# A change to a kernel

A Trainium2 kernel in Tile. Each change is traced through the code before it is run; then its result is given, and at the end why.

## The inputs

From the reference program:

~~~python
D_MODEL = 1024
BATCH = 1
SEQ = 1024
DEPTH = 1
DEC_BATCH = 1
DEC_SEQ = 64
PAST_LEN = 128
CHUNK = 64
Q_BLOCK = 128
A_HEADS = 4
A_HEAD_DIM = 128
A_WIDTH = A_HEADS * A_HEAD_DIM
B_HEADS = 4
B_HEAD_DIM = 64
B_WIDTH = B_HEADS * B_HEAD_DIM
C_GROUPS = 4
C_GROUP_DIM = 64
C_WIDTH = C_GROUPS * C_GROUP_DIM
POOL_WINDOWS = (2, 4, 8, 16)
POOL_STATE = 15
D_MIX = A_WIDTH + B_WIDTH + C_WIDTH
SPLIT_SIZES = (A_WIDTH, A_WIDTH, A_WIDTH, A_WIDTH, B_WIDTH, B_WIDTH, B_WIDTH, B_WIDTH, C_WIDTH, C_WIDTH)
D_IN = 4 * A_WIDTH + 4 * B_WIDTH + 2 * C_WIDTH
N_MEM = 256
X_HEADS = 4
X_HEAD_DIM = D_MODEL // X_HEADS
EPS = 1e-6
kernel_name = 'hybrid_stream_encoder_step'
F32 = jnp.float32
_drawn_inputs = setup_inputs
def setup_inputs(seed: int = 0) -> dict:
    key = jax.random.key(seed)
    ks = jax.random.split(key, 24)
    def nrm(k, shape, scale=1.0):
        return jax.random.normal(k, shape, F32) * scale
    def gain(k, shape, s=0.05):
        return 1.0 + s * jax.random.normal(k, shape, F32)
    return {
        'x_prompt': nrm(ks[0], (BATCH, SEQ, D_MODEL)),
        'x_sample': nrm(ks[1], (DEC_BATCH, DEC_SEQ, D_MODEL)),
        'mem_prompt': nrm(ks[2], (BATCH, N_MEM, D_MODEL)),
        'cache_sb_k': nrm(ks[3], (DEPTH, DEC_BATCH, PAST_LEN, B_HEADS, B_HEAD_DIM)),
        'cache_sb_v': nrm(ks[4], (DEPTH, DEC_BATCH, PAST_LEN, B_HEADS, B_HEAD_DIM)),
        'state_hgrn': nrm(ks[5], (DEPTH, DEC_BATCH, A_HEADS, A_HEAD_DIM, A_HEAD_DIM), 0.3),
        'state_pool': nrm(ks[6], (DEPTH, DEC_BATCH, POOL_STATE, C_WIDTH)),
        'cache_mem_k': nrm(ks[7], (DEPTH, DEC_BATCH, N_MEM, X_HEADS, X_HEAD_DIM)),
        'cache_mem_v': nrm(ks[8], (DEPTH, DEC_BATCH, N_MEM, X_HEADS, X_HEAD_DIM)),
        'norm_mix_pre': gain(ks[9], (DEPTH, D_MODEL)),
        'norm_mix_post': gain(ks[10], (DEPTH, D_MODEL)),
        'w_in': nrm(ks[11], (DEPTH, D_MODEL, D_IN), D_MODEL ** -0.5),
        'hgrn_lb_logits': nrm(ks[12], (DEPTH, A_WIDTH), 0.5),
        'hgrn_onorm_g': gain(ks[13], (DEPTH, A_WIDTH)),
        'w_pool': nrm(ks[14], (DEPTH, C_GROUPS, C_GROUP_DIM, C_GROUP_DIM), C_GROUP_DIM ** -0.5),
        'pool_scale': gain(ks[15], (DEPTH, C_WIDTH), 0.1),
        'w_out': nrm(ks[16], (DEPTH, D_MIX, D_MODEL), D_MIX ** -0.5),
        'norm_x_pre': gain(ks[17], (DEPTH, D_MODEL)),
        'norm_x_post': gain(ks[18], (DEPTH, D_MODEL)),
        'norm_mem': gain(ks[19], (DEPTH, D_MODEL)),
        'w_xq': nrm(ks[20], (DEPTH, D_MODEL, D_MODEL), D_MODEL ** -0.5),
        'w_xk': nrm(ks[21], (DEPTH, D_MODEL, D_MODEL), D_MODEL ** -0.5),
        'w_xv': nrm(ks[22], (DEPTH, D_MODEL, D_MODEL), D_MODEL ** -0.5),
        'w_xo': nrm(ks[23], (DEPTH, D_MODEL, D_MODEL), D_MODEL ** -0.5),
    }
def setup_inputs(seed=0):
    import zlib
    import numpy as np
    out = dict(_drawn_inputs(seed))
    spreads = {}
    factors = {'cache_sb_k': 3.301, 'state_hgrn': 7.858}
    for name, (base, spread) in spreads.items():
        noise = np.random.default_rng([zlib.crc32(name.encode()), seed]).standard_normal(out[name].shape)
        drawn = base * np.exp(spread * noise) if base else spread * noise
        out[name] = __import__('jax').numpy.asarray(drawn.astype(out[name].dtype))
    for name, factor in factors.items():
        out[name] = (out[name] * factor).astype(out[name].dtype)
    return out
~~~

## The kernel

This version passes the check below. Parts that the changes do not touch are left out, as marked.

~~~python
from contextlib import ExitStack
import concourse.bass as bass
import concourse.tile as tile
from concourse import mybir
from concourse.masks import make_identity
from concourse._compat import with_exitstack
F32 = mybir.dt.float32
F32R = mybir.dt.float32r
BF16 = mybir.dt.bfloat16
AF = mybir.ActivationFunctionType
ALU = mybir.AluOpType
AX = mybir.AxisListType
P = 128
D = 1024
KT = D // P
SEQ = 1024
SMP = 64
T = SEQ + SMP
NT = 9
NMEM = 256
EPS = 1e-6
QSCALE = 128 ** -0.5
NEG = -1e30
PIECES = ((0, 3), (3, 6), (6, 8))
CHUNKS = ((0, 384), (384, 384), (768, 320))
URGENT = 1500
TABLE = {AF.Exp: 0, AF.Sigmoid: 2, AF.Ln: 5, AF.Silu: 18}
LEVELS = (64, 32, 16, 8, 4, 2)
FINE = (16, 8, 4, 2)
KEYS = SEQ + P + SMP
XT = 5
WARM = 14
COL = dict(aq=0, af=512, ai=1024, ag=1536, bq=2048, bk=2304, bv=2560, bg=2816, cu=3072, cg=3328)
def _rows(i):
    return P if i < 8 else SMP
class Sched:
    class Task:
        def __init__(self, gen, name, slack=0.0):
            self.gen, self.name, self.dep, self.wait = gen, name, {}, None
            self.slack = slack
    def __init__(self):
        self.t = dict(PE=0.0, ACT=0.0, DVE=0.0, POOL=0.0)
        self.tasks, self.cur, self.done = [], None, {}
    def op(self, eng, cost):
        d = self.cur.dep if self.cur is not None else {}
        start = max([self.t[eng]] + [v for e, v in d.items() if e != eng])
        self.t[eng] = start + cost
        d[eng] = start + cost
        return d[eng]
    def fresh(self, **dep):
        self.cur.dep = dict(dep)
    def spawn(self, gen, name, slack=0.0):
        t = Sched.Task(gen, name, slack)
        t.dep = dict(self.cur.dep) if self.cur is not None else {}
        self.tasks.insert(len(self.tasks) - 1 if self.tasks else 0, t)
    def ready(self, t):
        if t.wait is not None:
            if t.wait not in self.done:
                return None
            return max([self.done[t.wait]] + [v for e, v in t.dep.items() if e != "PE"]) + t.slack
        return max([0.0] + [v for e, v in t.dep.items() if e != "PE"]) + t.slack
# ... lines 62 to 68 left out
                    continue
                if r <= self.t["PE"]:
                    best = t
                    break
                if when is None or r < when:
                    best, when = t, r
            assert best is not None, [(t.name, t.wait) for t in self.tasks]
            if best.wait is not None:
                best.dep["EV"] = self.done[best.wait]
                best.wait = None
            self.cur = best
            try:
                best.wait = next(best.gen)
            except StopIteration:
                self.done[best.name] = max([0.0] + list(best.dep.values()))
                self.tasks.remove(best)
            self.cur = None
@with_exitstack
def hybrid_step(
    ctx: ExitStack,
    tc: tile.TileContext,
    x_prompt, x_sample, mem_prompt, cache_sb_k, cache_sb_v, state_hgrn, state_pool,
    cache_mem_k, cache_mem_v, norm_mix_pre, norm_mix_post, w_in, hgrn_onorm_g,
    w_pool, pool_scale, w_out, norm_x_pre, norm_x_post, norm_mem, w_xq, w_xk, w_xv, w_xo,
    y_prompt, y_sample, p_sb_k, p_sb_v, p_hgrn, p_pool, p_mem_k, p_mem_v,
    s_sb_k, s_sb_v, s_hgrn, s_pool,
):
    nc = tc.nc
    PE, ACT, DVE, POOL, SP = nc.tensor, nc.scalar, nc.vector, nc.gpsimd, nc.sync
    xp, xs = x_prompt[0], x_sample[0]
    def xrows(i):
        return xp[i * P:(i + 1) * P, :] if i < 8 else xs[:, :]
    def yrows(i):
        return y_prompt[0, i * P:(i + 1) * P, :] if i < 8 else y_sample[0]
    class TP:
        def __init__(self, name, side):
            self.cm = tc.tile_pool(name=name, bufs=1, side=side, reuse_waits="tile")
            self.p = self.cm.__enter__()
        def __call__(self, shape, dt, tag, bufs=1):
            return self.p.tile(shape, dt, tag=tag, name=tag, bufs=bufs)
        def close(self):
            self.cm.__exit__(None, None, None)
    const = TP("const", "left")
    keep = TP("keep", "left")
    wpool = TP("wpool", "right")
    ps = ctx.enter_context(tc.tile_pool(name="ps", bufs=1, space=bass.MemoryType.PSUM))
    dram = ctx.enter_context(tc.tile_pool(name="scratch", bufs=1, space=bass.MemoryType.DRAM))
    x1d = dram.tile([T, D], F32, name="x1d")
    mkd = dram.tile([D, NMEM], F32, name="mkd")
    mvd = dram.tile([NMEM, D], F32, name="mvd")
    sch = Sched()
    cur = {}
    def ps_mm():
        return ps.tile([P, 512], F32, tag="mm", name="mm", bufs=3)
    def ps_tp():
        return ps.tile([P, 512], F32, tag="tp", name="tp", bufs=2)
    def ps_hg():
        return ps.tile([P, 512], F32, tag="hg", name="hg", bufs=3)
    def free(ap):
        n = 1
        for d in ap.shape[1:]:
            n *= d
        return n
    def mm(out, lhsT, rhs, start, stop, cost=None):
        n, m = free(rhs), free(lhsT)
        if cost is None:
            if lhsT.dtype == F32:
                cost = 0.04 if m <= 32 and n <= 32 else max(0.125 if m <= 64 else 0.22, n / 600.0)
            else:
                cost = max(0.113 if m > 64 else 0.06, n / 2400.0 + 0.005)
        sch.op("PE", cost)
        cur['PE'] = PE.matmul(out, lhsT=lhsT, rhs=rhs, start=start, stop=stop, skip_group_check=True)
    def tr(out, in_, n):
        sch.op("PE", 0.11)
        PE.transpose(out, in_, ident[:n, :n])
    def act(out, in_, func, **kw):
        t = TABLE.get(func)
        sw = 1.3 if t is not None and t != cur.get("table") else 0.0
        if t is not None:
            cur["table"] = t
        sch.op("ACT", 0.2 + sw + free(in_) / 1200.0)
        cur['ACT'] = ACT.activation(out, in_, func, **kw)
    def tt(out, a, b, op):
        sch.op("DVE", 0.07 + free(out) / 960.0)
        cur['DVE'] = DVE.tensor_tensor(out=out, in0=a, in1=b, op=op)
    def stt(out, a, s, b, op0, op1):
        sch.op("DVE", 0.07 + free(out) / 960.0)
        DVE.scalar_tensor_tensor(out=out, in0=a, scalar=s, in1=b, op0=op0, op1=op1)
    def tsc(out, a, s, op):
        sch.op("DVE", 0.07 + free(out) / 1920.0)
        DVE.tensor_scalar(out=out, in0=a, scalar1=s, scalar2=None, op0=op)
    def copy(out, a):
        sch.op("DVE", 0.07 + free(out) / 960.0)
        DVE.tensor_copy(out, a)
    def sub(out, a, b):
        tt(out, a, b, ALU.subtract)
    def urgent():
        return tc.high_priority(offset=URGENT)
    with tc.high_priority(offset=10 * URGENT):
        ones = const([P, P], F32, "ones")
        DVE.memset(ones, 1.0)
        ident = const([P, P], F32, "ident")
        make_identity(nc, ident)
        mhalf = const([P, 4], F32, "mhalf")
        POOL.memset(mhalf, -0.5)
        identb = const([P, P], BF16, "identb")
        negmask = const([P, P], BF16, "negmask")
        DVE.memset(negmask, 0.0)
        POOL.affine_select(out=negmask, in_=negmask, pattern=[[-1, P]], compare_op=ALU.is_gt,
                           fill=NEG, base=0, channel_multiplier=1)
        cur["masks"] = (identb, negmask)
        blkmask = const([P, 4], F32, "blkmask")
        DVE.memset(blkmask, 0.0)
        for i in range(4):
            DVE.memset(blkmask[32 * i:32 * i + 32, i:i + 1], 1.0)
        invw = const([P, 2], F32, "invw")
        invcnt = const([P, 2, 16], F32, "invcnt")
        for ct in range(2):
            POOL.iota(invcnt[:, ct, :], pattern=[[1, 16]], base=1, channel_multiplier=0,
                      allow_small_or_imprecise_dtypes=True)
            for g in range(2):
                w = float(2 << (2 * ct + g))
                rs = slice(64 * g, 64 * g + 64)
                DVE.memset(invw[rs, ct:ct + 1], 1.0 / w)
    def late_constants(pool):
        wpl = pool([P, 2, P], F32, "wpl")
        DVE.memset(wpl, 0.0)
        DVE.tensor_copy(identb, ident)
        for ct in range(2):
            for g in range(2):
                rs = slice(64 * g, 64 * g + 64)
                DVE.tensor_scalar(out=invcnt[rs, ct, :], in0=invcnt[rs, ct, :], scalar1=float(2 << (2 * ct + g)),
                                  scalar2=None, op0=ALU.min)
        DVE.reciprocal(invcnt, invcnt)
        for g in range(4):
            rs = slice(64 * (g % 2), 64 * (g % 2) + 64)
            POOL.dma_start(wpl[rs, g // 2, rs], w_pool[0, g])
        onorm = const([P, 4], F32, "onorm")
        POOL.dma_start(onorm, hgrn_onorm_g)
        pscale = const([P, 2], F32, "pscale")
        POOL.dma_start(pscale, pool_scale)
        cur["hgrn"] = (blkmask, onorm)
        cur["pool"] = (invw, invcnt, wpl, pscale)
    def scan_constants(pool):
        reset = pool([P, 512], F32, "reset")
        DVE.memset(reset, 1.0)
        DVE.memset(reset.rearrange("p (c t) -> p c t", t=P)[:, :, 0:1], 0.0)
        fmask = pool([P, 6, 32], F32, "fmask")
        DVE.memset(fmask, 0.0)
        for li, b in enumerate(FINE + (1,)):
            v = fmask[0:32, li, :].rearrange("p (n two b) -> p n two b", two=2, b=b)[:, :, 1, :]
            nb = 32 // (2 * b)
            DVE.memset(v, 1.0)
            POOL.affine_select(out=v, in_=v, pattern=[[-2 * b, nb], [0, b]], compare_op=ALU.is_ge,
                               fill=0.0, base=0, channel_multiplier=1)
            POOL.affine_select(out=v, in_=v, pattern=[[2 * b, nb], [0, b]], compare_op=ALU.is_ge,
                               fill=0.0, base=b - 1, channel_multiplier=-1)
        POOL.affine_select(out=fmask[0:32, 5, :], in_=fmask[0:32, 5, :], pattern=[[-1, 32]],
                           compare_op=ALU.not_equal, fill=QSCALE, base=0, channel_multiplier=1)
        for i in range(1, 4):
            POOL.dma_start(fmask[32 * i:32 * i + 32], fmask[0:32])
        cur["hgrn"] = (reset, fmask, *cur["hgrn"])
    C = keep([P, NT, KT, P], F32, "C")
    def load_gain(pool, src, tag="gain", bufs=1):
        t = pool([P, D], F32, tag, bufs)
        SP.dma_start(t, src[0:1, :].broadcast_to([P, D]))
        return t
    def wload(src):
        raw = wpool([P, KT, P], F32, "wraw", 2)
        SP.dma_start(raw, src)
        return raw
    def split(src, hi, lo):
        act(hi, src, AF.Copy)
        sub(lo, src, hi.bitcast(F32))
    def wblock(src, offset=None):
        save, sch.cur = sch.cur, Sched.Task(None, "w")
        with tc.high_priority(offset=URGENT if offset is None else offset):
            raw = wload(src)
            hi = wpool([P, KT, P], F32R, "whi", 2)
            lo = wpool([P, KT, P], F32R, "wlo", 2)
            split(raw, hi, lo)
        dep, sch.cur = sch.cur.dep, save
        return hi, lo, dict(dep)
    def small():
        return const([P, 8], F32, "small", 8)
    def warm(n):
        t, wz = ps_mm(), ones.bitcast(BF16)
        for _ in range(n):
            sch.op("PE", 0.2)
            cur['PE'] = PE.matmul(t[:, :256], lhsT=wz[:, :P], rhs=wz, start=True, stop=True, skip_group_check=True)
    def rstd_of(ms, n, w=1, more=None):
        r = small()
        sch.op("POOL", 0.6)
        if more is None:
            POOL.tensor_scalar(out=r[:n, :w], in0=ms, scalar1=EPS, scalar2=None, op0=ALU.add)
        else:
            POOL.tensor_scalar(out=r[:n, :w], in0=ms, scalar1=more, scalar2=EPS, op0=ALU.add, op1=ALU.add)
        POOL.tensor_tensor(out=r[:n, :w], in0=r[:n, :w], in1=mhalf[:n, :w], op=ALU.pow)
        return r
    def norm_rows(src, n, gain, hn, junk=None):
        ms = small()
        act((hn if junk is None else junk)[:n], src, AF.Square, scale=D ** -0.5, accum_out=ms[:n, 0:1])
        r = rstd_of(ms[:n, 0:1], n)
        stt(hn[:n], src, r[:n, 0:1], gain[:n], ALU.mult, ALU.mult)
    def transpose_split(hn, n, half, dhi, dlo, c0):
        pt = ps_tp().rearrange("p (k t) -> p k t", t=P)
        for k in range(4):
            kk = half * 4 + k
            tr(pt[:, k, :n], hn[:n, kk * P:(kk + 1) * P], n)
        ks = slice(half * 4, half * 4 + 4)
        split(pt[:, :, :n], dhi[:, ks, c0:c0 + n], dlo[:, ks, c0:c0 + n])
    def mm3(out, ops, every=0):
        n, cnt = len(ops), 0
        for i, (ahi, alo, bhi, blo) in enumerate(ops):
            mm(out, ahi, bhi, i == 0, False)
            mm(out, ahi, blo, False, False)
            mm(out, alo, bhi, False, i == n - 1)
            cnt += 3
            if every and cnt >= every and i < n - 1:
                cnt = 0
                yield None
    def run(gen):
        for _ in gen:
            pass
    def c_parts(t0, n):
        full = n // P
        out = [(t0 // P, 0, full, P)]
        if n % P:
            out.append((t0 // P + full, full * P, 1, n % P))
        return out
    def hgrn(h, st, hp, hgc):
        yield f"v{h}"
        logf, lnk, q, V = st["logf"], st["lnk"], st["q"], st["V"]
# ... lines 302 to 306 left out
        def prep(gi):
# ... lines 308 to 310 left out
            def g(tag, bufs=1):
                return hp([P, 512], F32, tag, bufs)[:, :width]
            G = g("G", 2)
            sch.op("DVE", 0.07 + width / 480.0)
            DVE.tensor_tensor_scan(G, reset[:, :width], lf, 0.0, ALU.mult, ALU.add)
            M = g("M")
            sub(M, lk, G)
            Gc = G.rearrange("p (c t) -> p c t", t=csz)
            E = {}
# ... lines 320 to 333 left out
            qf = hp([P, 2, 512], F32, "qf")[:, :, :width]
            sch.op("POOL", 0.1 + width / 1000.0)
            POOL.tensor_copy(qf[:, 1, :], qq)
            act(qf[:, 0, :], lf, AF.Exp)
            stt(qf[:, 0, :], qf[:, 0, :], QSCALE, qq, ALU.mult, ALU.mult)
# ... lines 339 to 348 left out
        def pause(us):
            sch.cur.dep["EV"] = sch.t["PE"] + us
            yield None
        def pe1(gi):
            t0, width, csz, v0 = groups[gi]
            nch, nq = width // csz, csz // 32
            x = ctxs[gi]
            E, k, qf, qq = x["E"], x["k"], x["qf"], x["qq"]
            AT = hp([P, 4, P], F32, "AT", 1)
            for c0 in range(0, nch, 2):
                cn = min(2, nch - c0)
                pB = ps_hg()[:, :384].rearrange("p (c l t) -> p c l t", l=6, t=32)
                for c in range(cn):
                    o = (c0 + c) * csz
                    for li, b in enumerate(FINE):
                        for i in range(nq):
                            sl = slice(o + 32 * i, o + 32 * i + 32)
                            mm(pB[32 * i:32 * i + 32, c, li, :], E[b][:, sl], E[b][:, sl], True, True)
                    for i in range(nq):
                        sl = slice(o + 32 * i, o + 32 * i + 32)
                        mm(pB[32 * i:32 * i + 32, c, 4:6, :], k[:, sl], qf[:, :, sl], True, True)
                    yield from pause(0.9)
                msk = hp([P, 2, 6, 32], F32, "msk")
# ... lines 372 to 376 left out
                DVE.tensor_reduce(out=dg[:csz, :cn], in_=msk[:csz, :cn].rearrange("p c l t -> p c t l"), axis=AX.X,
                                  op=ALU.add)
                tt(AT[:csz, c0:c0 + cn, :csz].rearrange("p c (i t) -> p c i t", t=32),
                   dg[:csz, :cn].unsqueeze(2).broadcast_to([csz, cn, nq, 32]),
                   blkmask[:csz, :nq].unsqueeze(1).unsqueeze(3).broadcast_to([csz, cn, nq, 32]), ALU.mult)
            pA = ps_hg().rearrange("p (c t) -> p c t", t=P)
            for c in range(nch):
                o = c * csz
                if csz == P:
                    mm(pA[0:64, c, 64:128], E[64][:, o:o + 64], E[64][:, o + 64:o + 128], True, True)
                for s in range(0, csz, 64):
                    mm(pA[s:s + 32, c, s + 32:s + 64], E[32][:, o + s:o + s + 32], E[32][:, o + s + 32:o + s + 64],
                       True, True)
            if csz == P:
                act(AT[0:64, :nch, 64:128], pA[0:64, :nch, 64:128], AF.Copy)
            for s in range(0, csz, 64):
                act(AT[s:s + 32, :nch, s + 32:s + 64], pA[s:s + 32, :nch, s + 32:s + 64], AF.Copy)
            pk = ps_tp()
            for c in range(nch):
                tr(pk[:csz, c * P:(c + 1) * P], x["Kh"][:, c * csz:(c + 1) * csz], P)
            Kt = hp([P, 512], F32, "Kt")
            act(Kt[:csz, :nch * P], pk[:csz, :nch * P], AF.Copy)
            x["AT"], x["Kt"] = AT, Kt
        def pe2a(gi, S):
            t0, width, csz, v0 = groups[gi]
            nch = width // csz
            x = ctxs[gi]
            pS = ps_hg().rearrange("p (c t) -> p c t", t=P)
            for c in range(nch):
                mm(pS[:, c, :], x["Kt"][:csz, c * P:(c + 1) * P], V[:csz, v0 + c, :], True, True)
            x["S"] = [S]
            for c in range(nch):
                Sn = hp([P, P], F32, "S", 6)
                if S is None:
                    copy(Sn, pS[:, c, :])
                else:
                    stt(Sn, S, x["eL"][:, c:c + 1], pS[:, c, :], ALU.mult, ALU.add)
                S = Sn
                x["S"].append(S)
        def pe2b(gi):
            t0, width, csz, v0 = groups[gi]
            nch = width // csz
            x = ctxs[gi]
            AT, Qh = x["AT"], x["Qh"]
            pO = ps_hg().rearrange("p (c t) -> p c t", t=P)
            for c in range(nch):
                o, S = c * csz, x["S"][c]
                mm(pO[:csz, c, :], AT[:csz, c, :csz], V[:csz, v0 + c, :], True, S is None)
                if S is not None:
                    mm(pO[:csz, c, :], Qh[:, o:o + csz], S, False, True)
            o_sb = hp([P, 4, P], F32, "o_sb", 1)
            ms = small()
            for c in range(nch):
                act(o_sb[:csz, c, :], pO[:csz, c, :], AF.Square, scale=P ** -0.5, accum_out=ms[:csz, c:c + 1])
            r = rstd_of(ms[:csz, :nch], csz, nch)
            tt(o_sb[:csz, :nch, :], pO[:csz, :nch, :], r[:csz, :nch].unsqueeze(2).broadcast_to([csz, nch, P]),
               ALU.mult)
            x["o"] = o_sb
        def pe3(gi):
            t0, width, csz, v0 = groups[gi]
            nch = width // csz
            o_sb = ctxs[gi]["o"]
            pT = ps_tp().rearrange("p (c t) -> p c t", t=P)
            for c in range(nch):
                tr(pT[:, c, :csz], o_sb[:csz, c, :], csz)
            i0 = t0 // P
            cs = C[:, i0:i0 + nch, h, :csz]
            stt(cs, pT[:, :nch, :csz], onorm[:, h:h + 1], cs, ALU.mult, ALU.mult)
        prep(0)
        yield None
        yield from pe1(0)
        prep(1)
        yield None
        pe2a(0, None)
        yield None
        pe2b(0)
        yield from pe1(1)
        prep(2)
        yield None
        pe2a(1, ctxs[0]["S"][-1])
        yield ("ag", h)
        pe3(0)
        yield None
        pe2b(1)
        SP.dma_start(p_hgrn[0, 0, h], ctxs[1]["S"][-1])
        yield from pe1(2)
        yield None
        pe3(1)
        pe2a(2, S0)
        yield None
        pe2b(2)
        SP.dma_start(s_hgrn[0, 0, h], ctxs[2]["S"][-1])
        yield None
        pe3(2)
    def sb_all(ops, pool):
        units = []
        for pair in range(2):
            for i in range(NT):
                base, W = (0, P * (i + 1)) if i < 8 else (SEQ, P + SMP)
                nkt = (W + P - 1) // P
                lo = 0 if W <= 512 else P * (nkt // 2)
                ps_ = [(lo, W)] if lo == 0 else [(lo, W), (0, lo)]
                for pi, (s0, s1) in enumerate(ps_):
                    units.append(dict(pair=pair, i=i, base=base, s0=s0, n=s1 - s0, first=pi == 0,
                                      last=pi == len(ps_) - 1, prev=[None, None]))
        for a, b in zip(units[:-1], units[1:]):
            b["before"] = a
        def scores(u):
            (qh, ql), (kh, kl), vb, cv = ops[u["pair"]]
            i, n, nq = u["i"], u["n"], _rows(u["i"])
            u["s"], u["m"] = [], []
            zs = [ps_hg(), ps_hg()]
            qs = slice(i * P, i * P + nq)
            ks = slice(u["base"] + u["s0"], u["base"] + u["s0"] + n)
            for pi, (q, k) in enumerate(((qh, kh), (qh, kl), (ql, kh))):
                for e in range(2):
                    own = slice(64 * e, 64 * e + 64)
                    mm(zs[e][:nq, :n], q[own, qs], k[own, ks], pi == 0, pi == 2 and not u["first"])
            if u["first"]:
                for z in zs:
                    mm(z[:nq, n - nq:n], cur["masks"][0][:nq, :nq], cur["masks"][1][:nq, :nq], False, True)
            for e, z in enumerate(zs):
                s = pool([P, 512], F32, "sm", 7)
                m = pool([P, 512], F32, "sm", 7)
                act(m[:nq, :n], z[:nq, :n], AF.Sigmoid, scale=-0.125)
                act(s[:nq, :n], z[:nq, :n], AF.Sigmoid, scale=0.125)
                p = None if u["first"] else u["before"]["m"][e]
                sch.op("DVE", 0.07 + n / 480.0)
                DVE.tensor_tensor_scan(m[:nq, :n][:, ::-1], m[:nq, :n][:, ::-1], m[:nq, :n][:, ::-1],
                                       1.0 if p is None else p[:nq, 0:1], ALU.mult, ALU.min)
                if p is not None:
                    tt(s[:nq, n - 1:n], s[:nq, n - 1:n], p[:nq, 0:1], ALU.mult)
                tt(s[:nq, :n - 1], s[:nq, :n - 1], m[:nq, 1:n], ALU.mult)
                u["s"].append(s)
                u["m"].append(m)
        def weights_T(u):
            i, n, nq = u["i"], u["n"], _rows(u["i"])
            npc = (n + P - 1) // P
            u["wT"] = []
            for e in range(2):
                s = u["s"][e]
                pt = ps_tp()
                wT = pool([P, 4, P], F32, "wT", 4)
                for c in range(npc):
                    w = min(P, n - c * P)
                    tr(pt[:w, c * P:c * P + nq], s[:nq, c * P:c * P + w], nq)
                ptv = pt.rearrange("p (c t) -> p c t", t=P)
                if i < 8:
                    act(wT[:, :npc, :], ptv[:, :npc, :], AF.Copy)
                else:
                    act(wT[:, 0, :nq], ptv[:, 0, :nq], AF.Copy)
                    act(wT[:SMP, 1, :nq], ptv[:SMP, 1, :nq], AF.Copy)
                u["wT"].append(wT)
        def values(u):
            (qh, ql), (kh, kl), vb, cv = ops[u["pair"]]
            i, n, nq = u["i"], u["n"], _rows(u["i"])
            npc = (n + P - 1) // P
            po = ps_hg() if u["first"] else u["before"]["po"]
            u["po"] = po
            for c in range(npc):
                for e in range(2):
                    own = slice(64 * e, 64 * e + 64)
                    first, last = u["first"] and c == 0, u["last"] and c == npc - 1
                    if i < 8:
                        mm(po[own, :nq], vb[:, u["s0"] // P + c, own], u["wT"][e][:, c, :], first, last, 0.147)
                    elif c == 0:
                        mm(po[own, :nq], cv[:, own], u["wT"][e][:, 0, :nq], first, last, 0.1)
                    else:
                        mm(po[own, :nq], vb[:SMP, 8, own], u["wT"][e][:SMP, 1, :nq], first, last, 0.1)
            if u["last"]:
                cs = C[:, i, 4 + u["pair"], :nq]
                tt(cs, po[:, :nq], cs, ALU.mult)
                sch.done[("sb", u["pair"], i)] = sch.t["DVE"]
        nu = len(units)
        for k in range(nu + 2):
            if k < nu:
                j, c = units[k]["pair"], units[k]["i"] // 3
                if units[k]["first"] and (k == 0 or units[k]["i"] % 3 == 0 or c == 2):
                    yield f"bv{j}{c}"
                ready = dict(sch.cur.dep)
                scores(units[k])
            if 0 <= k - 2 < nu:
                values(units[k - 2])
            if 0 <= k - 1 < nu:
                weights_T(units[k - 1])
            yield None
    def proj(wb, c, hT, every=6):
        t0, n = CHUNKS[c]
        o = ps_mm()
        hhi, hlo = hT[c]
        yield from mm3(o[:, :n], [(wb[0][:, k], wb[1][:, k], hhi[:, k, :n], hlo[:, k, :n]) for k in range(KT)], every)
        cur["o"] = o
    def gate_out(o, k, t0, n):
        for (i0, off, cnt, w) in c_parts(t0, n):
            act(C[:, i0:i0 + cnt, k, :w], o[:, off:off + cnt * w].rearrange("p (i t) -> p i t", t=w), AF.Silu)
    def token_major(src, dst):
        for i0 in range(0, NT, 4):
            pt = ps_tp().rearrange("p (c t) -> p c t", t=P)
            cn = min(NT, i0 + 4) - i0
            n = _rows(i0)
            for i in range(i0, i0 + cn):
                tr(pt[:n, i - i0, :], src[:, i * P:i * P + n], P)
            act(dst[:n, i0:i0 + cn, :], pt[:n, :cn, :], AF.Copy)
    def main():
        big = TP("hT", "left")
        hT = [(big([P, KT, n], F32R, f"hhi{c}"), big([P, KT, n], F32R, f"hlo{c}")) for c, (_, n) in enumerate(CHUNKS)]
        pool = TP("start", "right")
        names = [("mk", i) for i in range(KT)] + [("cu", 0), ("cu", 1)] + [("mv", i) for i in range(KT)]
        for h in range(4):
            names += [("af", h), ("aq", h), ("ai", h), ("ag", h)]
        names += [("cg", 0), ("cg", 1), ("bg", 0), ("bg", 1)]
        names += [("bq", 0), ("bk", 0), ("bv", 0), ("bq", 1), ("bk", 1), ("bv", 1)]
        wq, first = {}, []
        def prefetch(i):
            if i < len(names):
                kind, j = names[i]
                src = w_xk[j] if kind == "mk" else w_xv[j] if kind == "mv" else w_in[COL[kind] // P + j]
                if i < 2:
                    wq[i] = [wpool([P, KT, P], F32, "wraw", 2), wpool([P, KT, P], F32R, "whi", 2),
                             wpool([P, KT, P], F32R, "wlo", 2), {}]
                    first.append(wq[i])
                    for ks in (slice(0, 4), slice(4, 8)):
                        SP.dma_start(wq[i][0][:, ks], src[:, ks])
                else:
                    wq[i] = wblock(src)
        pad = 16
# ... lines 603 to 605 left out
        tiles = [("mem", i) for i in range(2)] + [("x", i) for i in range(NT)]
        def load_tile(ti):
            if ti < len(tiles):
                kind, i = tiles[ti]
                xts[ti] = pool([P, D], F32, "xt", XT)
                n = P if kind == "mem" else _rows(i)
                SP.dma_start(xts[ti][:n], mem_prompt[0, i * P:(i + 1) * P, :] if kind == "mem" else xrows(i))
        def prep_all():
            sch.fresh()
            def mem_T(i, half):
                pt = ps_tp().rearrange("p (k t) -> p k t", t=P)
                for k in range(4):
                    kk = half * 4 + k
                    tr(pt[:, k], xts[i][:, kk * P:(kk + 1) * P], P)
                return pt
            def square(i):
                ms = small()
                act(pool([P, D], BF16, "junk", 1), xts[i], AF.Square, scale=D ** -0.5, accum_out=ms[:, 0:1])
                return ms
            def spread(ms, i, pr):
                r = rstd_of(ms[:, 0:1], P)
                dg = pool([P, P], F32, "dg", 2)
                tsc(dg, ident, r[:, 0:1], ALU.mult)
                mm(pr[:, i * P:(i + 1) * P], ones, dg, True, True)
            def scaled(pt, half, tag):
                ks = slice(half * 4, half * 4 + 4)
                xg = pool([P, tot], F32, tag, 2 if tag == "u" else 1)[:, :512].rearrange("p (k t) -> p k t", t=P)
                tt(xg, pt, gT[:, ks].unsqueeze(2).broadcast_to([P, 4, P]), ALU.mult)
                return xg
            def high(xg, i, half):
                act(mhi[:, half * 4:half * 4 + 4, i * P:(i + 1) * P], xg, AF.Copy)
            def low(xg, i, half):
                d = (slice(None), slice(half * 4, half * 4 + 4), slice(i * P, (i + 1) * P))
                sub(mlo[d], xg, mhi[d].bitcast(F32))
            wraw, whi, wlo, _ = first[0]
            def w_high(half):
                ks = slice(half * 4, half * 4 + 4)
                act(whi[:, ks], wraw[:, ks], AF.Copy)
            def w_low(half):
                ks = slice(half * 4, half * 4 + 4)
                sub(wlo[:, ks], wraw[:, ks], whi[:, ks].bitcast(F32))
            with urgent(), tc.manual_schedule(engines={PE.engine, ACT.engine, DVE.engine}):
# ... lines 648 to 650 left out
                pgs = [ps_hg(), ps_hg()]
                for hf in range(2):
                    mm(pgs[hf], ones[32:33, :], g1row[:, hf * 512:hf * 512 + 512], True, True)
                ms0 = square(0)
                x00 = scaled(pts[0], 0, "s1")
# ... lines 656 to 674 left out
            def behind():
                st = ExitStack()
                for ins in last:
                    st.enter_context(tc.issue_after(ins.ins))
                return st
# ... lines 680 to 682 left out
            with urgent(), behind():
# ... lines 684 to 690 left out
                load_tile(XT + 1)
                for hf in range(2):
                    act(g1[:, hf * 512:hf * 512 + 512], pgs[hf], AF.Copy)
            sch.done["rbm"] = max(sch.cur.dep.values())
            yield None
            for ti, (kind, i) in list(enumerate(tiles))[2:]:
                sch.fresh()
                n = _rows(i)
# ... lines 699 to 727 left out
        def pooled(j, u):
            invw, invcnt, wpl, pscale = cur["pool"]
            for (c0, dst) in ((pad + SEQ - 15, p_pool), (so + SMP - 15, s_pool)):
                SP.dma_start(dst[j * P:(j + 1) * P, :], u[:, c0:c0 + 15])
            s1 = pool([P, tot], F32, "s1", 1)
            s2 = pool([P, tot], F32, "s2", 1)
# ... lines 734 to 752 left out
            for (t0, n) in CHUNKS:
                y = ps_hg()
                mm(y[:, :n], wpl[:, j, :], b[:, t0:t0 + n], True, True)
                for (i0, off, cnt, w) in c_parts(t0, n):
                    tsc(C[:, i0:i0 + cnt, 6 + j, :w],
                        y[:, off:off + cnt * w].rearrange("p (i t) -> p i t", t=w), pscale[:, j:j + 1], ALU.mult)
        def pool_all():
            yield from pooled(0, us[0])
            yield from pooled(1, us[1])
        st, sbops = {}, {}
        wo, wdeps = [], []
        def keys_values(bi, j, wbs, q):
# ... lines 765 to 772 left out
            sbops[j] = (q, (kh, kl), vb, cv)
            rows, cs = slice(j * P, (j + 1) * P), slice(j * P, (j + 1) * P)
            for c, (t0, n) in enumerate(CHUNKS):
                n1 = min(n, SEQ - t0)
                sch.fresh(**wbs[0][2])
# ... lines 778 to 815 left out
                if j == 1:
                    b0, b1 = PIECES[c]
                    pair = [big([P, KT, n], F32R, f"{x}{c}") for x in ("hhi", "hlo")]
                    wdeps.append(load_wide(w_out, pair, range(b0, b1)))
                    wo.append((slice(b0 * P, b1 * P), *pair))
                elif c == 1:
                    prefetch(bi + 2)
                    prefetch(bi + 3)
        def load_wide(src, tiles, blocks):
            save, sch.cur = sch.cur, Sched.Task(None, "w")
            hi, lo = tiles
            for i, cb in enumerate(blocks):
                with urgent():
                    raw = wload(src[cb])
                    cs = slice(i * P, (i + 1) * P)
                    act(hi[:, :, cs], raw, AF.Copy)
                    sub(lo[:, :, cs], raw, hi[:, :, cs].bitcast(F32))
            dep, sch.cur = dict(sch.cur.dep), save
            return dep
        for bi, (kind, j) in enumerate(names):
            if (kind, j) == ("cu", 0):
                wbs = [wq.pop(bi), wq.pop(bi + 1)]
                for c, (t0, n) in enumerate(CHUNKS):
                    n1 = min(n, SEQ - t0)
                    for j in range(2):
# ... lines 841 to 860 left out
            if bi == 2:
                with cur["behind"]():
                    late_constants(pool)
                for j2 in range(2):
                    u = pool([P, tot], F32, "u", 2)
                    DVE.memset(u[:, 0:pad], 0.0)
                    DVE.memset(u[:, pad + SEQ:pad + SEQ + 1], 0.0)
                    POOL.dma_start(u[:, so - 15:so], state_pool[j2 * P:(j2 + 1) * P, :])
                    us.append(u)
            sch.fresh(**wb[2])
            yield None
            if kind in ("mk", "mv"):
# ... lines 873 to 875 left out
                if bi == 0:
                    for pi, (w, m) in enumerate(((wb[0], mhi), (wb[0], mlo), (wb[1], mhi))):
                        for k in range(KT):
                            mm(o[:, :NMEM], w[:, k], m[:, k, :], pi == 0 and k == 0, pi == 2 and k == KT - 1)
                        yield None
                else:
                    yield from mm3(o[:, :NMEM], [(wb[0][:, k], wb[1][:, k], mhi[:, k, :], mlo[:, k, :])
                                                 for k in range(KT)], 6)
                rs = slice(j * P, (j + 1) * P)
                raw = pool([P, NMEM], F32, "mraw", 2)
                yield "rbm"
                with urgent():
                    tt(raw, o[:, :NMEM], rbm, ALU.mult)
                if kind == "mk":
                    POOL.dma_start(p_mem_k[rs, :], raw)
                    POOL.dma_start(mkd[rs, :], raw)
                else:
                    def mv_out(raw, rs):
                        yield None
                        pt = ps_tp().rearrange("p (c t) -> p c t", t=P)
                        for mt in range(2):
                            tr(pt[:, mt, :], raw[:, mt * P:(mt + 1) * P], P)
                        tm = pool([P, 2, P], F32, "mtm", 2)
                        act(tm, pt[:, 0:2, :], AF.Copy)
                        POOL.dma_start(p_mem_v[0, 0].rearrange("(i p) h d -> p i (h d)", p=P)[:, :, rs], tm)
                        POOL.dma_start(mvd[:, rs].rearrange("(i p) c -> p i c", p=P), tm)
                    sch.spawn(mv_out(raw, rs), f"mv{j}")
                if (kind, j) == ("mv", KT - 1):
                    yield "prep"
# ... lines 905 to 910 left out
            if kind == "af":
                if j >= 2:
                    yield f"hgrn{j - 2}"
                L = pool([P, T], F32, "L", 2)
# ... lines 915 to 917 left out
            elif kind == "ai":
# ... lines 919 to 921 left out
                V = pool([P, NT, P], F32, "V", 1)
# ... lines 923 to 925 left out
            elif kind == "cg":
                yield f"hgrn{1 + j}"
                tg = pool([P, T], F32, "L", 2)
            for c, (t0, n) in enumerate(CHUNKS):
                sch.fresh(**wb[2])
                yield ("x", c)
# ... lines 932 to 963 left out
                def v_tm(vT, V, j):
                    yield None
                    if j >= 1:
                        yield f"hgrn{j - 1}"
                    token_major(vT, V)
# ... lines 969 to 982 left out
        def open_h2():
            pool.close()
            h2["pool"] = h2p = TP("h2T", "right")
            h2["hT"] = [(h2p([P, KT, n], F32R, f"hhi{c}"), h2p([P, KT, n], F32R, f"hlo{c}"))
                        for c, (_, n) in enumerate(CHUNKS)]
            g3 = load_gain(h2p, norm_x_pre)
            def prep_h2(hT):
                for i in range(NT):
                    n = _rows(i)
                    sch.fresh()
                    yield ("x1", i)
                    hn = wpool([P, D], F32, "wraw", 2)
                    norm_rows(C[:n, i].rearrange("p k t -> p (k t)"), n, g3, hn)
                    yield None
                    for half in range(2):
                        transpose_split(hn, n, half, hT[i // 3][0], hT[i // 3][1], (i % 3) * P)
                    if i % 3 == 2:
                        sch.done[("h2", i // 3)] = max(sch.cur.dep.values())
            sch.spawn(prep_h2(h2["hT"]), "h2", 2.0)
        def side(i, res):
            n = _rows(i)
            with urgent():
                ahi = wpool([P, KT, P], F32R, "whi", 2)
                alo = wpool([P, KT, P], F32R, "wlo", 2) if n == P else ahi[:, :, n:]
                split(C[:, i, :, :n], ahi[:, :, :n], alo)
                SP.dma_start(C[:n, i].rearrange("p k t -> p (k t)"), res)
            return ahi, alo, dict(sch.cur.dep)
        def wide(i, sd, w, wdeps, bank):
            ahi, alo, dep = sd
            pp = []
            for (cs, whi, wlo), wd in zip(w, wdeps):
# ... lines 1014 to 1021 left out
                else:
                    for k in range(KT):
                        mm(p[:, :wn], ahi[:, k], whi[:, k, :wn], k == 0, False)
                        mm(p[:, :wn], ahi[:, k], wlo[:, k, :wn], False, k == KT - 1)
                        if k % 3 == 2:
                            yield None
                pp.append((cs, p[:, :wn]))
            cur["pp"] = pp
        def wide_norm(i, pp, gain):
# ... lines 1031 to 1034 left out
            u = t if n == P else wpool([P, D], F32, "wraw", 2)
            for pi, (cs, p) in enumerate(pp):
                if n < P:
                    act(u[:n, cs], p[n:2 * n], AF.Copy)
# ... lines 1039 to 1041 left out
                tt(t[:n, cs], p[:n], gain[:n, cs], ALU.mult)
                if 0 < pi < len(pp) - 1:
                    sch.op("POOL", 0.2)
                    POOL.tensor_tensor(out=ms[:n, 0:1], in0=ms[:n, 0:1], in1=ms[:n, pi:pi + 1], op=ALU.add)
            r = rstd_of(ms[:n, 0:1], n, more=ms[:n, pi:pi + 1])
            for cs, p in pp:
# ... lines 1048 to 1072 left out
        def softmax_rows(sc, n):
            mx = small()
            sch.op("DVE", 0.07 + 256 / 960.0)
            DVE.tensor_reduce(out=mx[:n, 0:1], in_=sc, axis=AX.X, op=ALU.max, negate=True)
            e = xq([P, NMEM], F32, "e", 4)
            act(e[:n], sc, AF.Exp, bias=mx[:n, 0:1], accum_out=mx[:n, 1:2])
            sch.op("DVE", 0.07)
            DVE.reciprocal(mx[:n, 2:3], mx[:n, 1:2])
            tsc(e[:n], e[:n], mx[:n, 2:3], ALU.mult)
            return e
        def cross(h, c, qhi, qlo, qs, kv):
            t0, n = CHUNKS[c]
            n1 = min(n, SEQ - t0)
            KTh, KTl, Vh, Vl, KTs, cvm = kv
            es = []
            for i in range(n1 // P):
                sc = ps_hg()
                ts_ = slice(i * P, (i + 1) * P)
                run(mm3(sc[:, :NMEM], [(qhi[:, dt, ts_], qlo[:, dt, ts_], KTh[:, dt, :], KTl[:, dt, :])
                                       for dt in range(2)]))
                es.append((softmax_rows(sc[:, :NMEM], P), P))
            if n1 < n:
                sc = ps_hg()
                for dt in range(2):
                    mm(sc[:SMP, :NMEM], qs[:, dt, :], KTs[:, dt, :], dt == 0, dt == 1)
                es.append((softmax_rows(sc[:SMP, :NMEM], SMP), SMP))
            yield None
            pts = [ps_tp(), ps_tp()]
            for i, (e, w) in enumerate(es):
                for mt in range(2):
                    tr(pts[mt][:, i * P:i * P + w], e[:w, mt * P:(mt + 1) * P], w)
# ... lines 1104 to 1113 left out
            for dt in range(2):
                o = ps_hg()
                cs = slice(dt * P, dt * P + P)
                run(mm3(o[:, :n1], [(Vh[:, mt, cs], Vl[:, mt, cs], PTh[:, mt, :n1], PTl[:, mt, :n1])
                                    for mt in range(2)]))
                if n1 < n:
                    for mt in range(2):
                        mm(o[:, n1:n], cvm[:, mt, cs], PTs[:, mt, :], mt == 0, mt == 1)
                for (j0, off, cnt, w) in c_parts(t0, n):
                    copy(C[:, j0:j0 + cnt, 2 * h + dt, :w],
# ... lines 1124 to 1127 left out
        for h in range(4):
# ... lines 1129 to 1144 left out
            wbs = [xw.pop(2 * h), xw.pop(2 * h + 1)]
            for c, (t0, n) in enumerate(CHUNKS):
                n1 = min(n, SEQ - t0)
                qhi = xq([P, 2, 384], F32R, "qhi", 2)
# ... lines 1149 to 1163 left out
                if h == 3:
                    b0, b1 = PIECES[c]
                    pair = [h2p([P, KT, n], F32R, f"{x}{c}") for x in ("hhi", "hlo")]
                    wdeps.append(load_wide(w_xo, pair, range(b0, b1)))
                    wx.append((slice(b0 * P, b1 * P), *pair))
                if prev is not None:
                    save = dict(sch.cur.dep)
# ... lines 1171 to 1188 left out
    keep.close()
    const.close()
_INS = ['x_prompt', 'x_sample', 'mem_prompt', 'cache_sb_k', 'cache_sb_v', 'state_hgrn', 'state_pool',
        'cache_mem_k', 'cache_mem_v', 'norm_mix_pre', 'norm_mix_post', 'w_in', 'hgrn_onorm_g',
        'w_pool', 'pool_scale', 'w_out', 'norm_x_pre', 'norm_x_post', 'norm_mem', 'w_xq', 'w_xk', 'w_xv', 'w_xo']
_OUTS = [((1, 1024, 1024), 'float32'), ((1, 64, 1024), 'float32'),
# ... lines 1195 to 1213 left out
def lay_out(i, a):
    import numpy as np
    if i in (2, 8):
        a = a.T.reshape(1, 1, a.shape[1], 4, 64)
    elif i in (5, 11):
        a = a.T.reshape(1, 1, 15, 256)
    elif i == 6:
        a = a.T.reshape(1, 1, NMEM, 4, 256)
    return np.ascontiguousarray(a)
def kernel(**inputs):
# ... lines 1224 to 1227 left out
    from concourse.bass_utils import run_bass_kernel_spmd as _run
    nc = _bacc.Bacc("TRN2", target_bir_lowering=False, num_devices=1)
    arrays, args = {}, []
    for name in _INS:
        a = lay_in(name, _np.asarray(inputs[name]))
        arrays[f"in_{name}_dram"] = a
        args.append(nc.dram_tensor(f"in_{name}_dram", a.shape, _mybir.dt.from_np(a.dtype), kind="ExternalInput").ap())
    for i, (shape, dtype) in enumerate(_OUTS):
        dt = _mybir.dt.from_np(_np.dtype(dtype))
        args.append(nc.dram_tensor(f"out_{i}_dram", shape, dt, kind="ExternalOutput").ap())
    with _tile.TileContext(nc) as tc:
        hybrid_step(tc, *args)
    r = _run(nc, [arrays], core_ids=[0])
    return tuple(lay_out(i, r.results[0][f"out_{i}_dram"]) for i in range(len(_OUTS)))
~~~

## The check

Each version is built for the chip and then run in the instruction-level simulator with its race detector on. The run must end, and the outputs must be finite and agree with the reference within bounds. A version can fail by a data race, a semaphore race, a deadlock, NaN or inf, wrong values, a read of memory that it has not written, or a refusal by the build. The simulator fills memory that was never written with NaN and refuses most reads of bytes that still belong to an earlier tile. Tile gives a tile its slot at its first write; tiles of one tag take their slots in the order in which the code first writes them, while other ready work may be reordered; a deadlock over slots is found when the kernel is built. The race detector takes semaphore waits and drains, with what follows from them, as order. Queue order serves between TensorE's matmuls and transposes, except in the row-tile case below; on another engine it does not order a compute instruction's write after an earlier compute instruction's read, whatever the distance. It also counts as data races, when nothing orders them, two engines on one PSUM bank and 32-partition quadrant, reads included; two matmuls from different row tiles of one tiling mode into one bank and quadrant; and two Pool instructions in which different Q7 cores both read or both write the same 16 partitions, the cores being counted from each operand's start partition. A wait on an engine's compute instruction covers its earlier compute instructions. Most reads of SBUF or PSUM bytes last written under another tensor's name are refused, padding included.

## Change 1, to the kernel above

~~~diff
--- before.py
+++ after.py
@@ -493,8 +493,11 @@
                     own = slice(64 * e, 64 * e + 64)
                     mm(zs[e][:nq, :n], q[own, qs], k[own, ks], pi == 0, pi == 2 and not u["first"])
             if u["first"]:
-                for z in zs:
-                    mm(z[:nq, n - nq:n], cur["masks"][0][:nq, :nq], cur["masks"][1][:nq, :nq], False, True)
+                parts = ((0, 0), (1, 64), (0, 64), (1, 0)) if nq == P else ((0, 0), (1, 0))
+                for mi, (e, r) in enumerate(parts):
+                    rs = slice(r, r + 64)
+                    mm(zs[e][:nq, n - nq:n], cur["masks"][0][rs, :nq], cur["masks"][1][rs, :nq], False,
+                       mi >= len(parts) - 2)
             for e, z in enumerate(zs):
                 s = pool([P, 512], F32, "sm", 7)
                 m = pool([P, 512], F32, "sm", 7)
~~~

### Trace

1. The single hunk, in `scores(u)` under `if u["first"]:`.
- Removed: one mask matmul per score tile `z`, contracting over partitions `:nq` of `identb` (lhsT) and `negmask` (rhs), output `z[:nq, n - nq:n]`, start False, stop True.
- Added: `parts`, four (e, r) pairs for nq = 128 and two for nq = 64. Each matmul reads partitions `rs = r:r+64` of both masks and writes `zs[e][:nq, n - nq:n]`, tag "hg", start False, stop on the last two.
- No new tile, tag, pool space or semaphore.

2. Arithmetic. The old product is sum over k in 0..127 of ident[k, m] · negmask[k, j] = negmask[m, j]. Does the split give the same?
- r = 0 contributes negmask[m, j] for m < 64 and exact zeros for m ≥ 64. r = 64 contributes the reverse.
- e = 0 gets (0,0) and (0,64). e = 1 gets (1,64) and (1,0). Each tile receives both halves once.
- For i = 8, nq = 64: parts (0,0), (1,0), rs = 0:64, which equals the old `[:nq, :nq]`.
The sums match in both cases.

3. Accumulation bits. The score matmul with pi = 0 has start True and writes `zs[e][:nq, :n]`, covering columns n−nq..n.
- Unit i = 0: n = 128, columns 0:128.
- Unit i = 4: W = 640, lo = 256, n = 384, columns 256:384.
- Unit i = 7: W = 1024, lo = 512, n = 512, columns 384:512.
- Unit i = 8: n = 192, columns 128:192.
The bits are set in each, so the new matmuls add. Stop flags: mi ≥ 2 marks (0,64) and (1,0), the last write to each tile. For nq = 64, mi ≥ 0 marks both. Each group closes once.

4. Operand legality and writers. lhsT is `identb[rs, :128]`, rhs is `negmask[rs, :128]`, both bf16 in SBUF, both starting at partition 0 or 64. The output starts at PSUM partition 0. The Trainium skill, "TensorE: Matmul & The Clock Gate", says the row tile follows the operands' start partition, among 0/32/64/96, so r = 64 selects row tile 64. `DVE.tensor_copy(identb, ident)` and `DVE.memset(negmask, 0.0)` with the `affine_select` write all 128 partitions under these names. Nothing unwritten is read.

5. Neighbours on TensorE, unit i = 0, pair 0. `zs = [ps_hg(), ps_hg()]` are two live tiles, so two banks, called A (e = 0) and B (e = 1). The score matmuls take `q[own, qs]`, `k[own, ks]` with `own = slice(64 * e, 64 * e + 64)`: 64 rows, output partitions 0:128. The sequence is:
- pi = 0, 1, 2: row tile 0 → A, row tile 64 → B, three times.
- mi = 0: row tile 0 → A.
- mi = 1: row tile 64 → B.
- mi = 2: row tile 64 → A.
- mi = 3: row tile 0 → B.
In the passing code each bank saw one 64-row tile, then a 128-row matmul of a different tiling mode. Now mi = 2 writes A from row tile 64, while mi = 0 and the e = 0 score matmuls wrote A from row tile 0. All have 64 rows and 128 output partitions, so one tiling mode, and all cover quadrants 0 to 3, columns 0:128.

6. Does anything order mi = 0 before mi = 2?
- The only instruction written between them is mi = 1, a matmul into B with no wait on mi = 0.
- The check grants queue order between TensorE instructions except across row tiles, and it names no distance that excuses the pair.
- Tile gives two TensorE instructions on one bank queue order only, so no semaphore is emitted between them.
- No other engine touches A until `act(m[:nq, :n], z[:nq, :n], AF.Sigmoid, scale=-0.125)`, which follows all four, so no chain of waits links the pair.
- The Trainium skill, "PSUM — Partial Sum Buffer", says different row tiles cannot access one bank at the same time, that software must synchronise them, and that such writes raised a collision when measured.
The interleaving puts one instruction between the two writes and no order. The pair (mi = 0, mi = 2) on A is unordered, as is (mi = 1, mi = 3) on B.

7. Reach. Every first unit with i = 0..7 has nq = 128 and repeats this: 8 units × 2 pairs.
For i = 8, (1,0) writes B from row tile 0 after the e = 1 score matmuls wrote it from row tile 64. Previously this matmul also read partitions `:64`, and the passing code holds that identical instruction, so it is no new access. The finding rests on the nq = 128 units.

8. Slots and deadlock. The "hg" requests, and the readers that release them, are unchanged in number and order. No wait left with the removed loop beyond those on the masks, which the new matmuls carry. The `sch.op` costs change only the issue interleaving of tasks.

9. Weighing. Values, bits, operands and slots hold. The cross-row-tile writes into one bank and quadrant occur in the first unit of `sb_all` on any schedule, since reordering adds no wait between them. A refusal by the build is possible but has no printed line behind it. The forecast is a data race on PSUM, first on bank A between (0,0) and (0,64).

Verdict before the run: it fails with a data race (chance of passing: 7 in 100).

### Result

The version failed with a data race.

~~~text
PsumBankConflict: PSUM bank conflict (core 0): PE WRITE(hg_5247) and the earlier PE WRITE(hg_5247) both use PSUM bank 7, partitions 0-31, and nothing orders them: the earlier instruction is PE instruction #3261 and engine PE is only synchronized with PE instructions through #3238. PSUM collision: two Tensor Engine matmuls from different row tiles (stationary operands at SBUF partitions 0 and 64, tiling mode 64x128) write the same PSUM bank quadrant (partitions 0-127 and 0-127) without ordering. The PE array runs different row tiles of one tiling mode concurrently; on trn2 this is NRT error 1004 (PSUM_COLLISION) at 4 or more fp32 columns per matmul and silently wrong sums at 1-2 columns.
Prior Instruction I-5255 :  PE Matmult out=[dt.float32@hg_5247_set:[[512, 128], [1, 128]]] in=[dt.bfloat16@negmask_82_set:[[128, 64], [1, 128]], dt.bfloat16@identb_81_set:[[128, 64], [1, 128]]] start_tensor_calc=False stop_tensor_calc=False tile_size=(64, 128) tile_position=(0, 0) ldweights=False 
Current Instruction I-5257 :  PE Matmult out=[dt.float32@hg_5247_set:[[512, 128], [1, 128]]] in=[dt.bfloat16@negmask_82_set+8192:[[128, 64], [1, 128]], dt.bfloat16@identb_81_set+8192:[[128, 64], [1, 128]]] start_tensor_calc=False stop_tensor_calc=True tile_size=(64, 128) tile_position=(64, 0) ldweights=False  update:S[PE_49]+=15
~~~

## Trying a fix

Step 6 found this pair: on `hg_5247`, I-5255 at tile_position (0, 0) is mi = 0 and I-5257 at (64, 0) is mi = 2. A repair must keep every write to `zs[e]` in row tile `64 * e`, so each half of `negmask` needs its own complete 64-row pattern.

~~~diff
--- before.py
+++ after.py
@@ -176,4 +176,7 @@
         DVE.memset(negmask, 0.0)
         POOL.affine_select(out=negmask, in_=negmask, pattern=[[-1, P]], compare_op=ALU.is_gt,
+                           fill=NEG, base=-64, channel_multiplier=1)
+        DVE.memset(negmask[0:64, :], 0.0)
+        POOL.affine_select(out=negmask[0:64, :], in_=negmask[0:64, :], pattern=[[-1, P]], compare_op=ALU.is_gt,
                            fill=NEG, base=0, channel_multiplier=1)
         cur["masks"] = (identb, negmask)
@@ -494,9 +497,9 @@
                     mm(zs[e][:nq, :n], q[own, qs], k[own, ks], pi == 0, pi == 2 and not u["first"])
             if u["first"]:
-                parts = ((0, 0), (1, 64), (0, 64), (1, 0)) if nq == P else ((0, 0), (1, 0))
-                for mi, (e, r) in enumerate(parts):
-                    rs = slice(r, r + 64)
-                    mm(zs[e][:nq, n - nq:n], cur["masks"][0][rs, :nq], cur["masks"][1][rs, :nq], False,
-                       mi >= len(parts) - 2)
+                for r in range(0, nq, 64):
+                    for e, z in enumerate(zs):
+                        own = slice(64 * e, 64 * e + 64)
+                        mm(z[r:r + 64, n - nq + r:n], cur["masks"][0][own, own], cur["masks"][1][own, :nq - r],
+                           False, True)
             for e, z in enumerate(zs):
                 s = pool([P, 512], F32, "sm", 7)
~~~

Bank A now sees only row tile 0 and bank B only row tile 64, scores included, so queue order serves. Both halves of `negmask` hold NEG from column k of row k on, which reproduces the old triangle; the omitted block was zero. No tile grows. New risks are the 64x64 tiles at output partition 64, a left-out reader of the old `negmask`, and changed `sch.op` costs that reshuffle tasks. All look small. Chance of passing: 87 in 100.

The patched version passed the check.

The run confirms that the rebuilt `negmask` and the 64-row matmuls, four per first unit for nq = 128 and two for i = 8, pass together; the patched version was not run on a chip. The try's "must" is too strict: a wait between the two row tiles' writes to a bank, or the old 128-row matmul, would also be a repair. The patch cures the fault: `own` keeps every write to `zs[e]` in one row tile, with no wait added. The alternation between row tiles stays. Given up are the 128-partition outputs and the contraction over both halves of the mask. No hunk was tested alone.

## Why change 1 failed

The rule stands in the check and in the Trainium skill, "PSUM — Partial Sum Buffer": different row tiles of one tiling mode may not write one bank and quadrant unless software orders them. For nq = 128 the kernel before the change was protected because each `zs[e]` took 64-row matmuls from `own` alone, then one 128-row mask matmul, which is of another tiling mode.

The patched version also removes the second pair, (1, 64) then (1, 0), which the message does not report.

A chip would be exposed too: that page measured error 1004 at 4 or more fp32 columns, and these write 128 (not run).

The trace in hindsight. Step 6 decided it, on the sequence of step 5, and named the reported pair. The result settles step 9's doubt: the build accepted the kernel. It also confirms step 5's single tiling mode for the two mask matmuls. Step 7 closed i = 8 on the passing code's instruction; the message names no such pair, and the patched version moves that matmul to `own`. Steps 5 and 7 take the score operands' start partitions from `own` on tiles made in left-out lines (`keys_values` gets `q` as an argument), and so does the try's "scores included"; the reported pair does not depend on them.

To carry over. When a matmul's contraction is split into partition halves, list for each PSUM tile the start partition of every matmul that writes it. Two row tiles of one tiling mode on one bank quadrant need a wait or a drain between them, and one matmul to another bank in between gave none here.
